# Attention stage: sharing the low-part subtraction between the Vector engine and GpSimd through an SBUF copy made by the Scalar engine

A Trainium2 kernel in raw Bass, reviewed for correctness before it was run.

## The reference

~~~python
import jax, jax.numpy as jnp
from jax import lax
import numpy as np
D_MODEL = 1024
BATCH = 1
SEQ = 4096
DEPTH = 1
CHUNK = 64
D_MIX = D_MODEL
ML_WIDTH = D_MIX // 2
ML_HEADS = 4
ML_HEAD_DIM = ML_WIDTH // ML_HEADS
SB_WIDTH = D_MIX - ML_WIDTH
SB_HEADS = 8
SB_HEAD_DIM = SB_WIDTH // SB_HEADS
CONV_K = 4
Q_BLOCK = 128
EPS = 1e-6
IN_SIZES = [2 * ML_WIDTH,
            ML_WIDTH,
            ML_WIDTH,
            ML_WIDTH,
            2 * ML_HEADS,
            SB_WIDTH,
            SB_WIDTH,
            SB_WIDTH,
            SB_WIDTH]
N_IN = sum(IN_SIZES)
IN_SPLITS = [int(s) for s in np.cumsum(IN_SIZES)[:-1]]
kernel_name = "hymba_mlstm_stickbreaking_layer"
def _rmsnorm(x, g):
    xf = x.astype(jnp.float32)
    r = lax.rsqrt(jnp.mean(xf * xf, axis=-1, keepdims=True) + EPS)
    return (xf * r).astype(x.dtype) * g
def _causal_conv(u, w, b):
    C = u.shape[-1]
    out = lax.conv_general_dilated(u, w[:, None, :].astype(u.dtype), window_strides=(1,),
                                   padding=[(CONV_K - 1, 0)],
                                   dimension_numbers=('NWC', 'WIO', 'NWC'),
                                   feature_group_count=C)
    return out + b
def _mlstm(q, k, v, i_pre, f_pre):
    B, S, H, d = q.shape
    nc = S // CHUNK
    L = CHUNK
    f32 = jnp.float32
    def chunked(t):
        t = t.reshape((B, nc, L) + t.shape[2:])
        return jnp.moveaxis(t, 3, 1)
    q = chunked(q).astype(f32)
    k = chunked(k).astype(f32) * (d ** -0.5)
    v = chunked(v).astype(f32)
    ig = chunked(i_pre).astype(f32)
    logf = jax.nn.log_sigmoid(chunked(f_pre).astype(f32))
    b = jnp.cumsum(logf, axis=-1)
    a = b[..., -1]
    g = a[..., None] - b + ig
    m_loc = jnp.max(g, axis=-1)
    w = jnp.exp(g - m_loc[..., None])
    wk = w[..., None] * k
    C_loc = jnp.einsum('bhcsk,bhcsv->bhckv', wk, v)
    n_loc = jnp.sum(wk, axis=-2)
    def step(carry, xs):
        C, n, m = carry
        a_c, m_l, C_l, n_l = xs
        m_new = jnp.maximum(a_c + m, m_l)
        s_old = jnp.exp(a_c + m - m_new)
        s_loc = jnp.exp(m_l - m_new)
        C_new = s_old[..., None, None] * C + s_loc[..., None, None] * C_l
        n_new = s_old[..., None] * n + s_loc[..., None] * n_l
        return (C_new, n_new, m_new), (C, n, m)
    init = (jnp.zeros((B, H, d, d), f32), jnp.zeros((B, H, d), f32), jnp.zeros((B, H), f32))
    xs = (jnp.moveaxis(a, 2, 0), jnp.moveaxis(m_loc, 2, 0),
          jnp.moveaxis(C_loc, 2, 0), jnp.moveaxis(n_loc, 2, 0))
    _, (C_prev, n_prev, m_prev) = lax.scan(step, init, xs)
    C_prev = jnp.moveaxis(C_prev, 0, 2)
    n_prev = jnp.moveaxis(n_prev, 0, 2)
    m_prev = jnp.moveaxis(m_prev, 0, 2)
    causal = jnp.tril(jnp.ones((L, L), dtype=bool))
    Dlog = b[..., :, None] - b[..., None, :] + ig[..., None, :]
    Dlog = jnp.where(causal, Dlog, -jnp.inf)
    inter_log = b + m_prev[..., None]
    m_t = jnp.maximum(inter_log, jnp.max(Dlog, axis=-1))
    Dw = jnp.exp(Dlog - m_t[..., None])
    inter_w = jnp.exp(inter_log - m_t)
    qk = jnp.einsum('bhctd,bhcsd->bhcts', q, k) * Dw
    num = (inter_w[..., None] * jnp.einsum('bhctk,bhckv->bhctv', q, C_prev)
           + jnp.einsum('bhcts,bhcsv->bhctv', qk, v))
    den = inter_w * jnp.einsum('bhctk,bhck->bhct', q, n_prev) + jnp.sum(qk, axis=-1)
    h = num / jnp.maximum(jnp.abs(den), jnp.exp(-m_t))[..., None]
    return jnp.moveaxis(h, 1, 3).reshape(B, S, H, d)
def _stick_breaking(q, k, v):
    B, S, H, d = q.shape
    f32 = jnp.float32
    q = q.astype(f32) * (d ** -0.5)
    k = k.astype(f32)
    v = v.astype(f32)
    outs = []
    for blk in range(S // Q_BLOCK):
        t0 = blk * Q_BLOCK
        t1 = t0 + Q_BLOCK
        qb = q[:, t0:t1]
        kb = k[:, :t1]
        vb = v[:, :t1]
        z = jnp.einsum('bthd,bshd->bhts', qb, kb)
        strict = jnp.arange(t1)[None, :] < jnp.arange(t0, t1)[:, None]
        log_beta = jax.nn.log_sigmoid(z)
        log_keep = jnp.where(strict, jax.nn.log_sigmoid(-z), 0.0)
        after = lax.cumsum(log_keep, axis=3, reverse=True) - log_keep
        A = jnp.where(strict, jnp.exp(log_beta + after), 0.0)
        outs.append(jnp.einsum('bhts,bshd->bthd', A, vb))
    return jnp.concatenate(outs, axis=1)
def setup_inputs(seed: int = 0) -> dict:
    key = jax.random.key(seed)
    ks = jax.random.split(key, 14)
    f32 = jnp.float32
    x = jax.random.normal(ks[0], (BATCH, SEQ, D_MODEL), f32)
    c = jax.random.normal(ks[1], (BATCH, D_MODEL), f32)
    w_ada = jax.random.normal(ks[2], (D_MODEL, 3 * D_MODEL), f32) * (0.5 * D_MODEL ** -0.5)
    b_ada = 0.02 * jax.random.normal(ks[3], (3 * D_MODEL,), f32)
    g_pre = 1.0 + 0.02 * jax.random.normal(ks[4], (D_MODEL,), f32)
    w_in = jax.random.normal(ks[5], (D_MODEL, N_IN), f32) * (D_MODEL ** -0.5)
    b_igate = 0.1 * jax.random.normal(ks[6], (ML_HEADS,), f32)
    b_fgate = jnp.linspace(3.0, 6.0, ML_HEADS, dtype=f32) + 0.02 * jax.random.normal(ks[7], (ML_HEADS,), f32)
    conv_w = jax.random.normal(ks[8], (CONV_K, 2 * ML_WIDTH), f32) * (CONV_K ** -0.5)
    conv_b = 0.02 * jax.random.normal(ks[9], (2 * ML_WIDTH,), f32)
    g_ml_head = 1.0 + 0.02 * jax.random.normal(ks[10], (ML_HEADS, ML_HEAD_DIM), f32)
    w_out = jax.random.normal(ks[11], (D_MIX, D_MODEL), f32) * (D_MIX ** -0.5)
    g_post = 1.0 + 0.02 * jax.random.normal(ks[12], (D_MODEL,), f32)
    return {"x": x, "c": c, "w_ada": w_ada, "b_ada": b_ada, "g_pre": g_pre,
            "w_in": w_in, "b_igate": b_igate, "b_fgate": b_fgate,
            "conv_w": conv_w, "conv_b": conv_b, "g_ml_head": g_ml_head,
            "w_out": w_out, "g_post": g_post}
def reference(x, c, w_ada, b_ada, g_pre, w_in, b_igate, b_fgate, conv_w, conv_b,
              g_ml_head, w_out, g_post):
    B, S, _ = x.shape
    for _layer in range(DEPTH):
        mod = jax.nn.silu(c) @ w_ada + b_ada
        shift, scale, gate = jnp.split(mod, 3, axis=-1)
        h = _rmsnorm(x, g_pre) * (1.0 + scale[:, None, :]) + shift[:, None, :]
        proj = h @ w_in
        (ml_qk, ml_v, ml_o, ml_z, ml_gates,
         sb_q, sb_k, sb_v, sb_z) = jnp.split(proj, IN_SPLITS, axis=-1)
        ml_qk = jax.nn.silu(_causal_conv(ml_qk, conv_w, conv_b))
        ml_q, ml_k = jnp.split(ml_qk, 2, axis=-1)
        i_pre = ml_gates[..., :ML_HEADS] + b_igate
        f_pre = ml_gates[..., ML_HEADS:] + b_fgate
        hs = (B, S, ML_HEADS, ML_HEAD_DIM)
        h_ml = _mlstm(ml_q.reshape(hs), ml_k.reshape(hs), ml_v.reshape(hs), i_pre, f_pre)
        h_ml = jax.nn.sigmoid(ml_o.reshape(hs).astype(jnp.float32)) * h_ml
        h_ml = _rmsnorm(h_ml, g_ml_head).reshape(B, S, ML_WIDTH)
        h_ml = h_ml.astype(x.dtype) * jax.nn.silu(ml_z)
        ss = (B, S, SB_HEADS, SB_HEAD_DIM)
        h_sb = _stick_breaking(sb_q.reshape(ss), sb_k.reshape(ss), sb_v.reshape(ss))
        h_sb = h_sb.reshape(B, S, SB_WIDTH).astype(x.dtype) * jax.nn.silu(sb_z)
        y = jnp.concatenate([h_ml, h_sb], axis=-1) @ w_out
        x = x + gate[:, None, :] * _rmsnorm(y, g_post)
    return x
_drawn_inputs = setup_inputs
def setup_inputs(seed=0):
    import zlib
    import numpy as np
    out = dict(_drawn_inputs(seed))
    spreads = {}
    factors = {'g_pre': 6.729, 'b_igate': 200.0, 'conv_b': 172.073, 'g_ml_head': 94.355, 'g_post': 77.918}
    for name, (base, spread) in spreads.items():
        noise = np.random.default_rng([zlib.crc32(name.encode()), seed]).standard_normal(out[name].shape)
        drawn = base * np.exp(spread * noise) if base else spread * noise
        out[name] = __import__('jax').numpy.asarray(drawn.astype(out[name].dtype))
    for name, factor in factors.items():
        out[name] = (out[name] * factor).astype(out[name].dtype)
    return out
~~~

## The kernel before

This version passed the check below.

Parts that the change does not touch are left out, as marked.

~~~python
import concourse.bass as bass
from concourse import mybir
from contextlib import ExitStack
F32 = mybir.dt.float32
F32R = mybir.dt.float32r
BF16 = mybir.dt.bfloat16
ALU = mybir.AluOpType
ACT = mybir.ActivationFunctionType
P = 128
D = 1024
S = 4096
KT = D // P
CH = 512
NCH = S // CH
TPC = CH // P
NT = S // P
MH, MD = 4, 128
SH, SD = 8, 64
EPS = 1e-6
K_SCALE = float(MD) ** -0.5
Z_SCALE = float(SD) ** -0.5
BIG = 1.0e30
C_QK, C_V, C_O, C_Z, C_G = 0, 1024, 1536, 2048, 2560
C_SQ, C_SK, C_SV, C_SZ = 2568, 3080, 3592, 4104
class Count:
# ... lines 26 to 36 left out
    def up(self, k=1):
        self.now += k
        return self.value()
def identity(pool, tile, sem, n):
    pool.memset(tile, 0.0).then_inc(sem, 1)
    pool.wait_ge(sem, n + 1)
    pool.affine_select(out=tile, in_=tile, compare_op=ALU.not_equal, fill=1.0, base=0,
                       pattern=[[-1, P]], channel_multiplier=1).then_inc(sem, 1)
def stage_norm(nc, x, c, w_ada, b_ada, g_pre, g_post, hT_d, gg_d):
    NB = 3 * D // CH
    with ExitStack() as ctx:
        sb = lambda n, s, d=F32: ctx.enter_context(nc.sbuf_tensor("n_" + n, s, d))
        ps = lambda n, s, d=F32: ctx.enter_context(nc.psum_tensor("n_" + n, s, d))
        sem = lambda n: ctx.enter_context(nc.semaphore("n_" + n))
# ... lines 51 to 103 left out
        def _(act):
# ... lines 105 to 107 left out
            with act.Fori(0, NCH // 2) as i:
                for p in range(2):
# ... lines 110 to 112 left out
                    act.wait_ge(var_ready, 2 * i + p + 1)
                    act.activation(rt[:], var[:], ACT.Sqrt).then_inc(rt_ready, 1)
                    act.wait_ge(col_ready, 2)
                    for k in range(0, KT, 2):
# ... lines 117 to 122 left out
        def _(dve):
# ... lines 124 to 138 left out
            with dve.Fori(0, NCH // 2) as i:
                for p in range(2):
# ... lines 141 to 145 left out
                    n.now = 5 * p
                    dve.reciprocal(r0[:], rt[:]).then_inc(r_step, 1)
                    dve.wait_ge(r_step, n.up())
                    dve.tensor_tensor(r1[:], r0[:], r0[:], ALU.mult).then_inc(r_step, 1)
# ... lines 150 to 166 left out
        def _(pe):
# ... lines 168 to 180 left out
            with pe.Fori(0, NCH // 2) as i:
                for p in range(2):
                    pe.wait_ge(xn_ready, 2 * TPC * i + TPC * (p + 1))
                    for k in range(KT):
                        pe.wait_ge(a_evac if k % 2 == 0 else v_evac, KT * i + KT // 2 * p + k // 2 + 1)
                        for t in range(TPC):
                            last = pe.transpose(bank[k][:, t * P:(t + 1) * P], xn[:, t, k * P:(k + 1) * P], ident[:])
                        last.then_inc(tr_done, 1)
CONV, SPLIT, VO, ZV, GATED = range(5)
GROUPS = [
# ... lines 191 to 196 left out
def stage_project(nc, w_in, b_igate, b_fgate, conv_w, conv_b, g_ml, hT_d, out):
    NG = len(GROUPS)
    W = 1024
    with ExitStack() as ctx:
        sb = lambda n, s, d=F32: ctx.enter_context(nc.sbuf_tensor("p_" + n, s, d))
        ps = lambda n, s, d=F32: ctx.enter_context(nc.psum_tensor("p_" + n, s, d))
        sem = lambda n: ctx.enter_context(nc.semaphore("p_" + n))
# ... lines 204 to 243 left out
        def _(sp):
# ... lines 245 to 273 left out
            for g, (kind, _) in enumerate(GROUPS):
# ... lines 275 to 278 left out
                with sp.Fori(0, NCH // 2) as i:
# ... lines 280 to 284 left out
                    for p in range(2):
                        sp.wait_ge(h_lo, h_split.up())
                        sp.dma_start(hraw[:], h_v[2 * i + (p + 1)]).then_inc(h_in, 16)
                        for b in range(banks(kind)):
# ... lines 289 to 297 left out
                            else:
                                sp.wait_ge(free[b], freed[b].value())
                            sp.dma_start(place(kind, b, 2 * i + p), tile).then_inc(st_a[s], 16)
                            if kind == SPLIT:
                                stored_low[s].up()
# ... lines 303 to 341 left out
        def _(pool):
# ... lines 343 to 347 left out
            pool.wait_ge(h_hi, 1)
            pool.tensor_tensor(hlo[:, 0], hraw[:], hhi[:, 0].bitcast(F32), ALU.subtract).then_inc(h_lo, 1)
            got, vin, vstep, vout = Count(1), Count(), Count(), Count()
            def hold(semaphore, value):
                pool.wait_ge(semaphore, value)
                pool.sem_inc(pool_held, 1)
            for g, (kind, _) in enumerate(GROUPS):
# ... lines 355 to 358 left out
                with pool.Fori(0, NCH // 2) as i:
                    enter([got, vin, vstep, vout], i, [2, 256 * dv, 24 * dv, 256 * dv])
                    for p in range(2):
                        pool.wait_ge(h_hi, got.up())
                        pool.tensor_tensor(hlo[:, 1 - p], hraw[:], hhi[:, 1 - p].bitcast(F32), ALU.subtract).then_inc(h_lo, 1)
                        if not dv:
                            continue
                        for e in range(2):
                            row = 16 * P * (g - 2) + (4 * i + (2 * p + e)) * P
                            for q in range(2):
# ... lines 369 to 371 left out
                                pool.wait_ge(dv_in, vin.up(32))
                                pool.tensor_tensor(va[:], va[:], vb[:], ALU.subtract).then_inc(dv_step, 1)
                                hold(dv_step, vstep.up())
                                pool.tensor_copy(vh[:].bitcast(F32R), va[:]).then_inc(dv_step, 1)
                                pool.wait_ge(dv_step, vstep.up())
                                pool.tensor_tensor(vb[:].bitcast(F32R), va[:], vh[:], ALU.subtract).then_inc(dv_step, 1)
                                hold(dv_step, vstep.up())
                                dst = out["dw"][4 * q:4 * q + 4, 4 * (g - 2) + i, :, 2 * p + e, :].rearrange("h p e -> p h e")
# ... lines 380 to 385 left out
        def _(act):
            act.wait_ge(h_in, 16)
            act.copy(hhi[:, 0], hraw[:]).then_inc(h_hi, 1)
            for b in range(8):
                act.sem_inc(free[b], 1)
# ... lines 391 to 393 left out
            for g, (kind, cols) in enumerate(GROUPS):
# ... lines 395 to 399 left out
                for k in range(KT):
                    act.copy(whi[:, k, 0:width], wraw[:, k, 0:width]).then_inc(w_hi, 1)
                with act.Fori(0, NCH // 2) as i:
                    conv = kind == CONV
# ... lines 404 to 407 left out
                    for p in range(2):
# ... lines 409 to 411 left out
                        act.wait_ge(full[last_bank], fulls[last_bank].value())
                        act.copy(hhi[:, 1 - p], hraw[:]).then_inc(h_hi, 1)
                        def conv_gate(b):
                            act.wait_ge(conv_done, cdone.up())
                            act.activation(ob[:, b % 4], y[:, b % 2], ACT.Sigmoid).then_inc(sig_step, 1)
                        for b in range(banks(kind)):
                            s = b % 4
                            act.wait_ge(full[b], fulls[b].up())
                            if kind == CONV:
                                act.copy(u[:, b % 2, 3:], bank[b][:]).then_inc(u_ready, 1)
                                if b:
                                    conv_gate(b - 1)
                            elif kind == SPLIT:
                                other = (b + 4) % 8
                                act.wait_ge(free[other], freed[other].value())
                                act.wait_ge(st_a[s], 16 * slot[s].up())
                                act.copy(oa[:, s].bitcast(F32R), bank[b][:]).then_inc(ready[s], 1)
                            elif kind == VO and b % 2:
                                act.wait_ge(st_a[s], 16 * slot[s].up())
# ... lines 431 to 443 left out
        def _(dve):
            for s in range(4):
                dve.sem_inc(st_a[s], 16)
                dve.sem_inc(st_b[s], 16)
            dve.memset(tail[:], 0.0).then_inc(conv_step, 1)
            dve.wait_ge(conv_step, 1)
# ... lines 450 to 452 left out
            for g, (kind, cols) in enumerate(GROUPS):
                width = sum(w for _, w in cols)
                for k in range(KT):
                    dve.wait_ge(w_hi, KT * g + k + 1)
                    dve.tensor_tensor(wlo[:, k, 0:width], wraw[:, k, 0:width], whi[:, k, 0:width].bitcast(F32),
                                      ALU.subtract).then_inc(w_lo, 1)
                with dve.Fori(0, NCH // 2) as i:
                    conv = kind == CONV
# ... lines 461 to 467 left out
                    for p in range(2):
                        def conv_out(b):
                            s = b % 4
                            dve.wait_ge(sig_step, sg.up())
                            dve.wait_ge(st_a[s], 16 * slot[s].up())
                            dve.scalar_tensor_tensor(out=oa[:, s], in0=y[:, b % 2], scalar=1.0 if b < 4 else K_SCALE,
                                                     in1=ob[:, s], op0=ALU.mult, op1=ALU.mult).then_inc(ready[s], 1)
                        for b in range(banks(kind)):
                            s = b % 4
                            if kind == CONV:
# ... lines 478 to 487 left out
                                for j in range(1, 4):
                                    dve.wait_ge(conv_step, cs.up())
                                    dve.scalar_tensor_tensor(out=yy, in0=uu[:, j:j + CH], scalar=cw[:, j, b:b + 1], in1=yy,
                                                             op0=ALU.mult, op1=ALU.add).then_inc(conv_step if j < 3 else conv_done, 1)
                                if b:
                                    conv_out(b - 1)
# ... lines 494 to 498 left out
                            if kind == SPLIT:
                                slot[s].up()
                                dve.wait_ge(ready[s], rdy[s].value())
                                dve.wait_ge(st_b[s], 16 * slot_b[s].up())
                                dve.tensor_tensor(ob[:, s].bitcast(F32R), bank[b][:], oa[:, s], ALU.subtract).then_inc(free[b], 1)
                            elif (kind == ZV and b % 2 == 0) or (kind == GATED and b < 4):
                                dve.wait_ge(sig_step, sg.up())
                                dve.wait_ge(st_a[s], 16 * slot[s].up())
                                if kind == ZV:
# ... lines 508 to 510 left out
                                    dve.tensor_tensor(oa[:, s], y[:, 0], gml[:], ALU.mult).then_inc(ready[s], 1)
                                else:
                                    dve.tensor_tensor(oa[:, s], bank[b][:], ob[:, s], ALU.mult).then_inc(free[b], 1)
                            elif kind == GATED:
                                dve.wait_ge(st_a[s], 16 * slot[s].up())
                                dve.tensor_scalar(oa[0:8, s], bank[b][0:8, :], gbias[:], None, ALU.add).then_inc(free[b], 1)
                            elif kind == VO and b % 2:
                                slot[s].up()
                            else:
                                dve.wait_ge(st_a[s], 16 * slot[s].up())
                                dve.tensor_copy(oa[:, s], bank[b][:]).then_inc(free[b], 1)
# ... lines 522 to 524 left out
def stage_gates(nc, d, cols):
    with ExitStack() as ctx:
        sb = lambda n, s, dt=F32: ctx.enter_context(nc.sbuf_tensor("g_" + n, s, dt))
        ps = lambda n, s, dt=F32: ctx.enter_context(nc.psum_tensor("g_" + n, s, dt))
        sem = lambda n: ctx.enter_context(nc.semaphore("g_" + n))
# ... lines 530 to 573 left out
        def _(dve):
            dve.wait_ge(act_step, 3)
            dve.scalar_tensor_tensor(out=logf[:], in0=fg[:], scalar=0.0, in1=soft[:],
                                     op0=ALU.min, op1=ALU.subtract).then_inc(dve_step, 1)
            dve.wait_ge(dve_step, 1)
            dve.wait_ge(const, 6)
            dve.tensor_tensor_scan(b[:], keep[:], logf[:], 0.0, ALU.mult, ALU.add).then_inc(dve_step, 1)
            dve.wait_ge(dve_step, 2)
            dve.tensor_tensor(u[:], ig[:], b[:], ALU.subtract).then_inc(dve_step, 1)
            dve.tensor_copy(carry[:, P:S:P], b[:, P - 1:S - P:P]).then_inc(dve_step, 1)
            dve.wait_ge(dve_step, 4)
# ... lines 585 to 592 left out
            dve.wait_ge(ends_in, 32)
            dve.tensor_tensor(xw[:], tr[0][:], mlast[:].rearrange("p h c -> p c h"), ALU.subtract).then_inc(dve_step, 1)
            dve.tensor_tensor(xs[:].rearrange("p c h -> p h c"), mprev[:], mlast[:], ALU.subtract).then_inc(dve_step, 1)
            dve.tensor_tensor(xe[:], tr[2][:], mcol[:], ALU.add).then_inc(dve_step, 1)
        @block.tensor
        def _(pe):
            pe.wait_ge(const, 2)
            pe.wait_ge(dve_step, 5)
            for q, rows in enumerate((u, m, b)):
                for c in range(NT):
                    last = pe.transpose(tr[q][:, c, :], rows[:, c * P:(c + 1) * P], ident[0:MH, 0:MH])
                last.then_inc(tr_done, 1)
def stage_attend(nc, d):
    STEPS = []
    n = 0
    for r in range(NCH):
        for j in range(NCH - 1 - r, -1, -1):
            STEPS += [(n, r, NCH - 1 - r, j, q) for q in range(TPC)]
            n += 1
    N = len(STEPS)
    row_last = {r: max(k for k, s in enumerate(STEPS) if s[1] == r) for r in range(NCH)}
    ZB, RB = 3, 3
    with ExitStack() as ctx:
        sb = lambda n, s, dt=F32: ctx.enter_context(nc.sbuf_tensor("a_" + n, s, dt))
        ps = lambda n, s, dt=F32: ctx.enter_context(nc.psum_tensor("a_" + n, s, dt))
        sem = lambda n: ctx.enter_context(nc.semaphore("a_" + n))
        q_sb = sb("q", [P, S], F32R)
        khi, klo = sb("khi", [P, S], F32R), sb("klo", [P, S], F32R)
        dw = sb("dw", [P, NT, P], F32R)
        keep = sb("keep", [P, 3, CH])
        prod = sb("prod", [P, 2, TPC, CH])
        hi, lo = sb("hi", [P, 4, CH], F32R), sb("lo", [P, 4, CH], F32R)
        zeros = sb("zeros", [P, CH])
        ident, identb, maskb = sb("ident", [P, P]), sb("identb", [P, P], BF16), sb("maskb", [P, P], BF16)
        lowsum, osum, gate = sb("lowsum", [SD, 2, CH]), sb("osum", [SD, 2, CH]), sb("gate", [SD, 2, CH])
        vrow, v_e = sb("vrow", [NT, SH * SD]), sb("v_e", [SD, SH * NT])
        z = [ps(f"z{k}", [P, CH]) for k in range(ZB)]
        rt = [ps(f"rt{k}", [P, CH]) for k in range(RB)]
        acc = [ps(f"acc{k}", [P, CH]) for k in range(2)]
        const, v_in, ve_tr, ve_done = sem("const"), sem("v_in"), sem("ve_tr"), sem("ve_done")
        chunk_in = [sem(f"chunk_in{k}") for k in range(NCH)]
        z_done, keep_done, scan_done = sem("z_done"), sem("keep_done"), sem("scan_done")
        rt_done, hi_done, lo_done, av_done = sem("rt_done"), sem("hi_done"), sem("lo_done"), sem("av_done")
        low_done, sum_done, add_done, gated = sem("low_done"), sem("sum_done"), sem("add_done"), sem("gated")
        gate_in, o_st = [sem("gate_in0"), sem("gate_in1")], [sem("o_st0"), sem("o_st1")]
        held, held_sp = sem("held"), sem("held_sp")
        block = ctx.enter_context(nc.Block())
        KEEP0, SCAN0, RT0, LO0, AV0, SUM0 = ZB, 3, 8, RB, 4, 2
        def lo_col(k):
            _, _, c, j, q = STEPS[k]
            return q * P if c == j else 0
        def width(k):
            _, _, c, j, q = STEPS[k]
            return (q + 1) * P if c == j else CH
        @block.sync
        def _(sp):
            def load_chunk(k, h):
                t, hh = slice(k * CH, (k + 1) * CH), (slice(h * SD, (h + 1) * SD) if isinstance(h, int) else bass.ds(h * SD, SD))
                for tile, part, src in ((q_sb, 0, "sqh"), (q_sb, 1, "sql"), (khi, 0, "skh"), (khi, 1, "skh"), (klo, 0, "skl"), (klo, 1, "skl")):
                    sp.dma_start(tile[part * SD:(part + 1) * SD, t].bitcast(F32), d[src][hh, t]).then_inc(chunk_in[k], 16)
                sp.dma_start(dw[:, k * TPC:(k + 1) * TPC, :].bitcast(F32), d["dw"][h, k]).then_inc(chunk_in[k], 16)
            def load_gate(r, h):
                c, hh = NCH - 1 - r, (slice(h * SD, (h + 1) * SD) if isinstance(h, int) else bass.ds(h * SD, SD))
                sp.dma_start(gate[:, r % 2], d["sbz"][hh, c * CH:(c + 1) * CH]).then_inc(gate_in[r % 2], 16)
            sp.dma_start(vrow[:], d["sbv"][1:S + 1, :].rearrange("(b r) e -> r b e", r=P)[P - 1]).then_inc(v_in, 16)
            load_chunk(NCH - 1, 0)
            load_gate(0, 0)
            load_gate(1, 0)
            for k in range(NCH - 2, -1, -1):
                load_chunk(k, 0)
            def head(h, last):
                for r in range(NCH):
                    c = NCH - 1 - r
                    if not last:
                        sp.wait_ge(sum_done, NCH * h + (r + 1 + SUM0))
                        sp.sem_inc(held_sp, 1)
                        load_chunk(c, h + 1)
                    sp.wait_ge(gated, NCH * h + (r + 1))
                    sp.sem_inc(held_sp, 1)
                    hh = slice(h * SD, (h + 1) * SD) if isinstance(h, int) else bass.ds(h * SD, SD)
                    sp.dma_start(d["hsb"][c * TPC:(c + 1) * TPC, hh, :].rearrange("j e t -> e j t"),
                                 osum[:, r % 2].rearrange("e (j t) -> e j t", j=TPC)).then_inc(o_st[r % 2], 16)
                    if r + 2 < NCH:
                        load_gate(r + 2, h)
                    elif not last:
                        load_gate(r + 2 - NCH, h + 1)
            with sp.Fori(0, SH - 1) as h:
                head(h, False)
            head(SH - 1, True)
            for p in range(2):
                sp.wait_ge(o_st[p], 16 * (SH * NCH // 2 + 1))
        @block.gpsimd
        def _(pool):
            identity(pool, ident[:], const, 0)
            pool.memset(zeros[:], 0.0).then_inc(const, 1)
            pool.memset(maskb[:], 0.0).then_inc(const, 1)
            pool.wait_ge(const, 4)
            pool.affine_select(out=maskb[:], in_=maskb[:], compare_op=ALU.is_gt, fill=-BIG, base=0,
                               pattern=[[-1, P]], channel_multiplier=1).then_inc(const, 1)
            pool.tensor_copy(identb[:], ident[:]).then_inc(const, 1)
            pool.wait_ge(ve_done, 1)
            with pool.Fori(0, SH) as h:
                for r in range(NCH):
                    c = NCH - 1 - r
                    o = osum[:, r % 2].rearrange("e (j t) -> e j t", j=TPC)
                    pool.wait_ge(sum_done, NCH * h + (r + 1 + SUM0))
                    pool.sem_inc(held, 1)
                    pool.tensor_tensor(o, o, v_e[:, bass.ds(h * NT + c * TPC, TPC)].unsqueeze(2).to_broadcast([SD, TPC, P]),
                                       ALU.add).then_inc(add_done, 1)
                    pool.wait_ge(add_done, NCH * h + (r + 1))
                    pool.sem_inc(held, 1)
                    pool.wait_ge(gate_in[r % 2], h * (16 * NCH // 2) + 16 * (r // 2 + 1))
                    pool.tensor_tensor(osum[:, r % 2], osum[:, r % 2], gate[:, r % 2], ALU.mult).then_inc(gated, 1)
        @block.tensor
        def _(pe):
            pe.wait_ge(const, 6)
            pe.wait_ge(v_in, 16)
            for h in range(SH):
                last = pe.transpose(z[0][0:SD, h * NT:(h + 1) * NT], vrow[:, h * SD:(h + 1) * SD], ident[0:NT, 0:NT])
            last.then_inc(ve_tr, 1)
            pe.wait_ge(ve_done, 1)
            pe.sem_inc(rt_done, RT0)
            pe.sem_inc(av_done, AV0)
            with pe.Fori(0, SH) as h:
                def scores(k):
                    n, r, c, j, q = STEPS[k]
                    if q == 0:
                        pe.wait_ge(chunk_in[j], h * 112 + 112)
                    pe.wait_ge(keep_done, N * h + (k + 1))
                    w, bank = width(k), z[k % ZB]
                    t, s = c * CH + q * P, slice(j * CH, j * CH + w)
                    pe.matmul(bank[:, 0:w], q_sb[:, t:t + P], khi[:, s], start=True, stop=False)
                    last = pe.matmul(bank[:, 0:w], q_sb[:, t:t + P], klo[:, s], start=False, stop=c != j)
                    if c == j:
                        last = pe.matmul(bank[:, q * P:w], identb[:], maskb[:], start=False, stop=True)
                    last.then_inc(z_done, 1)
                def turn(k):
                    n, r, c, j, q = STEPS[k]
                    if q == 0:
                        pe.wait_ge(scan_done, N * h + (4 * n + 4 + SCAN0))
                    pe.wait_ge(lo_done, N * h + (k + 1))
                    for i in range(q if c == j else 0, TPC):
                        last = pe.transpose(rt[k % RB][:, i * P:(i + 1) * P], prod[:, n % 2, i, q * P:(q + 1) * P], ident[:])
                    last.then_inc(rt_done, 1)
                def weigh(k):
                    n, r, c, j, q = STEPS[k]
                    if c == j and q == 0:
                        pe.wait_ge(sum_done, NCH * h + (r + 1))
                    pe.wait_ge(lo_done, N * h + (k + 1 + LO0))
                    t = lo_col(k)
                    w = dw[:, j * TPC + q, :]
                    pe.matmul(acc[r % 2][:, t:], w, hi[:, k % 4, t:], start=(c == j and q == 0), stop=False)
                    pe.matmul(acc[r % 2][:, t:], w, lo[:, k % 4, t:], start=False, stop=k == row_last[r]).then_inc(av_done, 1)
                for k in range(4):
                    scores(k)
                for k in range(N + 3):
                    if k + 4 < N:
                        scores(k + 4)
                    if k < N:
                        turn(k)
                    if k >= 3:
                        weigh(k - 3)
        @block.scalar
        def _(act):
            act.sem_inc(keep_done, KEEP0)
            act.wait_ge(ve_tr, 1)
            act.copy(v_e[:], z[0][0:SD, 0:SH * NT]).then_inc(ve_done, 1)
            with act.Fori(0, SH) as h:
                def gate_of(k):
                    w = width(k)
                    act.wait_ge(z_done, N * h + (k + 1))
                    act.wait_ge(scan_done, N * h + (k + 1))
                    act.activation(keep[:, k % 3, 0:w], z[k % ZB][:, 0:w], ACT.Sigmoid, scale=-Z_SCALE).then_inc(keep_done, 1)
                def row_out(r):
                    act.wait_ge(av_done, N * h + (row_last[r] + 1 + AV0))
                    act.wait_ge(sum_done, NCH * h + (r + 1))
                    act.copy(lowsum[:, r % 2], acc[r % 2][SD:P, :]).then_inc(low_done, 1)
                for k in range(4):
                    gate_of(k)
                for k in range(N):
                    if k + 4 < N:
                        gate_of(k + 4)
                    t = lo_col(k)
                    act.wait_ge(rt_done, N * h + (k + 1 + RT0))
                    act.wait_ge(av_done, N * h + (k + 1))
                    act.copy(hi[:, k % 4, t:], rt[k % RB][:, t:]).then_inc(hi_done, 1)
                    for r in range(NCH):
                        if row_last[r] + 4 == k:
                            row_out(r)
                row_out(NCH - 1)
        @block.vector
        def _(dve):
            dve.sem_inc(scan_done, SCAN0)
            dve.sem_inc(lo_done, LO0)
            dve.sem_inc(sum_done, SUM0)
            for p in range(2):
                dve.sem_inc(o_st[p], 16)
            dve.wait_ge(const, 6)
            with dve.Fori(0, SH) as h:
                def scan(k):
                    n, r, c, j, q = STEPS[k]
                    w = width(k)
                    dve.wait_ge(keep_done, N * h + (k + 1 + KEEP0))
                    dve.wait_ge(rt_done, N * h + (4 * (n - 1) + RT0))
                    first = 1.0
                    if c != j:
                        dve.wait_ge(scan_done, N * h + (k - 4 + 1 + SCAN0))
                        first = prod[:, (n - 1) % 2, q, 0:1]
                    dve.tensor_tensor_scan(prod[:, n % 2, q, 0:w][:, ::-1], keep[:, k % 3, 0:w][:, ::-1], zeros[:, 0:w],
                                           first, ALU.mult, ALU.add).then_inc(scan_done, 1)
                def row_out(r):
                    dve.wait_ge(low_done, NCH * h + (r + 1))
                    dve.wait_ge(o_st[r % 2], h * (16 * NCH // 2) + 16 * (r // 2 + 1))
                    dve.tensor_tensor(osum[:, r % 2], acc[r % 2][0:SD, :], lowsum[:, r % 2], ALU.add).then_inc(sum_done, 1)
                for k in range(4):
                    scan(k)
                for k in range(N):
                    if k + 4 < N:
                        scan(k + 4)
                    t = lo_col(k)
                    dve.wait_ge(hi_done, N * h + (k + 1))
                    dve.tensor_tensor(lo[:, k % 4, t:], rt[k % RB][:, t:], hi[:, k % 4, t:].bitcast(F32), ALU.subtract).then_inc(lo_done, 1)
                    for r in range(NCH):
                        if row_last[r] + 4 == k:
                            row_out(r)
                row_out(NCH - 1)
def stage_mix(nc, d, cols, x, w_out, gg_d, y):
    VW = MD + 1
    with ExitStack() as ctx:
        sb = lambda n, s, dt=F32: ctx.enter_context(nc.sbuf_tensor("m_" + n, s, dt))
        ps = lambda n, s, dt=F32: ctx.enter_context(nc.psum_tensor("mp_" + n, s, dt))
        sem = lambda n: ctx.enter_context(nc.semaphore("m_" + n))
        wraw = sb("wraw", [P, KT, D])
        whi, wlo = sb("whi", [P, KT, D], F32R), sb("wlo", [P, KT, D], F32R)
        ggb = sb("ggb", [P, D])
        ident, maskb = sb("ident", [P, P]), sb("maskb", [P, P])
        qT, kT, mb = (sb(n, [P, 2, MH, P]) for n in ("qT", "kT", "mb"))
        v = sb("v", [P, 2, MH, VW])
        so, szg = sb("so", [P, 2, MH, MD]), sb("szg", [P, 2, MH, MD])
        sbt, xt, ot = sb("sbt", [P, 2, MH, P]), sb("xt", [P, 2, D]), sb("ot", [P, 2, D])
        gap, dwt = sb("gap", [P, MH, P]), sb("dwt", [P, MH, P])
        wq, qs, pm, kn = (sb(n, [P, MH, P]) for n in ("wq", "qs", "pm", "kn"))
        state = sb("state", [P, MH, VW])
        dneg, den, rden = (sb(n, [P, MH]) for n in ("dneg", "den", "rden"))
        hp, hf = sb("hp", [P, MH, MD]), sb("hf", [P, MH, MD])
        sq, sqy = sb("sq", [P, MH, MD], BF16), sb("sqy", [P, 2, CH], BF16)
        ss, sv, sl, s0, s1, s2, s3 = (sb(n, [P, MH]) for n in ("ss", "sv", "sl", "s0", "s1", "s2", "s3"))
        ys, yv, yl, y0, y1, y2, y3 = (sb(n, [P, 2]) for n in ("ys", "yv", "yl", "y0", "y1", "y2", "y3"))
        shi, slo = sb("shi", [P, 2, MH, P], F32R), sb("slo", [P, 2, MH, P], F32R)
        mhi, mlo = sb("mhi", [P, MH, P], F32R), sb("mlo", [P, MH, P], F32R)
        t_ps, s_ps = ps("t", [P, MH, P]), ps("s", [P, MH, P])
        n_ps = [ps(f"n{k}", [P, 2, VW]) for k in range(2)]
# ... lines 845 to 853 left out
        def after(eng, semaphore, value):
            if not isinstance(value, int) or value > 0:
                eng.wait_ge(semaphore, value)
        def over_chunks(eng, body, ahead):
# ... lines 858 to 866 left out
        def _(sp):
            def load(c, p):
                dst = [(qT, d["mlq"][c]), (kT, d["mlk"][c])]
                for tile, src in dst:
                    sp.dma_start(tile[:, p], src).then_inc(ch_in[p], 16)
                rows = slice(c * P, (c + 1) * P) if isinstance(c, int) else bass.ds(c * P, P)
                sp.dma_start(v[:, p, :, 0:MD], d["v"][rows, :].rearrange("t (h e) -> t h e", h=MH)).then_inc(ch_in[p], 16)
                sp.dma_start(so[:, p], d["so"][rows, :].rearrange("t (h e) -> t h e", h=MH)).then_inc(ch_in[p], 16)
# ... lines 875 to 877 left out
            def load_x(c, p):
                rows = slice(c * P, (c + 1) * P) if isinstance(c, int) else bass.ds(c * P, P)
                sp.dma_start(xt[:, p], x[0, rows, :]).then_inc(x_in[p], 16)
            sp.dma_start(wraw[:], w_out.rearrange("(k p) n -> p k n", p=P)).then_inc(e["w_in"], 16)
# ... lines 882 to 884 left out
            def store(c, p):
                after(sp, e["fin_done"], c + 1)
                rows = slice(c * P, (c + 1) * P) if isinstance(c, int) else bass.ds(c * P, P)
                sp.sem_inc(e["held"], 1)
                sp.dma_start(y[0, rows, :], ot[:, p]).then_inc(out_st[p], 16)
            def body(c, half, p):
                first, last = isinstance(c, int) and c == 0, isinstance(c, int) and c == NT - 1
                if not last:
                    after(sp, e["hf_done"], MH * c)
                    after(sp, e["slo_done"], c)
                    after(sp, e["state_done"], MH * (c + 1))
                    sp.sem_inc(e["held"], 1)
                    load(c + 1, 1 - p)
                if not first:
                    store(c - 1, 1 - p)
                if not last:
                    load_x(c + 1, 1 - p)
            over_chunks(sp, body, 2)
# ... lines 903 to 906 left out
        def _(pool):
# ... lines 908 to 914 left out
            def body(c, half, p):
# ... lines 916 to 919 left out
                after(pool, e["shi_done"], c + 1)
                pool.tensor_tensor(slo[:, p], sbt[:, p], shi[:, p].bitcast(F32), ALU.subtract).then_inc(e["slo_done"], 1)
                if not (isinstance(c, int) and c == 0):
                    pool.wait_ge(x_in[1 - p], 16 * (half + p))
                    pool.wait_ge(e["o_done"], 2 * c)
# ... lines 925 to 930 left out
        def _(pe):
# ... lines 932 to 942 left out
            def project(c, p, ks, parts):
                for nb in range(2):
                    for k in ks:
                        hi, lo = parts[0][:, k % MH], parts[1][:, k % MH]
                        cc = slice(nb * CH, (nb + 1) * CH)
                        for q, (a, b) in enumerate(((hi, whi), (hi, wlo), (lo, whi))):
                            last = pe.matmul(y_ps[nb][:], a, b[:, k, cc], start=(k == MH and q == 0), stop=(k == MH - 1 and q == 2))
                return last
            def project_sb(c, p):
                after(pe, e["o_done"], 2 * c)
                after(pe, e["slo_done"], c + 1)
                project(c, p, range(MH, KT), (shi[:, p], slo[:, p]))
            def turn_h(c):
                after(pe, e["hf_done"], MH * (c + 1))
                after(pe, e["kn_done"], MH * (c + 2 if not (isinstance(c, int) and c == NT - 1) else c + 1))
                for h in range(MH):
                    last = pe.transpose(t_ps[:, h], hf[:, h], ident[:])
# ... lines 960 to 977 left out
            def body(c, half, p):
                turn_and_score(c, half, p)
                first = isinstance(c, int) and c == 0
                if not first:
                    project_sb(c - 1, 1 - p)
                    turn_h(c - 1)
                recur(c, p)
                if not first:
                    project_ml(c - 1, 1 - p)
            body(0, 0, 0)
# ... lines 988 to 997 left out
        def _(act):
            def split_w():
                act.wait_ge(e["w_in"], 16)
                for k in range(KT):
                    act.copy(whi[:, k], wraw[:, k]).then_inc(e["w_hi"], 1)
            def split_h(c):
                after(act, e["h_tr"], c + 1)
                after(act, e["y_done"], c)
                act.copy(mhi[:], t_ps[:]).then_inc(e["mhi_done"], 1)
            def norm_y(c):
                after(act, e["y_done"], c + 1)
# ... lines 1009 to 1015 left out
            def body(c, half, p):
# ... lines 1017 to 1031 left out
                after(act, e["y_done"], c - 1)
                act.copy(shi[:, p], sbt[:, p]).then_inc(e["shi_done"], 1)
                first = isinstance(c, int) and c == 0
                if not first:
# ... lines 1036 to 1055 left out
        def _(dve):
# ... lines 1057 to 1069 left out
            def low_h(c):
                after(dve, e["mhi_done"], c + 1)
                dve.tensor_tensor(mlo[:], t_ps[:], mhi[:].bitcast(F32), ALU.subtract).then_inc(e["mlo_done"], 1)
            def norm_y(c, p, stored):
                after(dve, e["ysq_done"], 2 * c + 2)
# ... lines 1075 to 1084 left out
            def body(c, half, p):
# ... lines 1086 to 1089 left out
                for h in range(MH):
                    dve.scalar_tensor_tensor(out=gap[:, h], in0=mb[:, p, h], scalar=dyn(cols["u"], h), in1=maskb[:],
                                             op0=ALU.subtract, op1=ALU.max).then_inc(e["gap_done"], 1)
                after(dve, e["dwt_done"], c + 1)
                after(dve, e["s_done"], c + 1)
# ... lines 1095 to 1128 left out
            for k in range(KT):
                dve.wait_ge(e["w_hi"], k + 1)
                dve.tensor_tensor(wlo[:, k], wraw[:, k], whi[:, k].bitcast(F32), ALU.subtract).then_inc(e["w_lo"], 1)
            body(1, 0, 1)
            with dve.Fori(0, NT // 2 - 1) as i:
# ... lines 1134 to 1137 left out
def program(nc, x, c, w_ada, b_ada, g_pre, w_in, b_igate, b_fgate, conv_w, conv_b, g_ml_head, w_out, g_post, y):
    def scratch(name, *shape):
        return nc.dram_tensor("scratch_" + name, shape, F32, kind="Internal").ap()
# ... lines 1141 to 1150 left out
    with ExitStack() as ctx:
        cols = {k: ctx.enter_context(nc.sbuf_tensor("c_" + k, [P, NT, MH], F32)) for k in ("u", "wk", "decay", "floor")}
        cols["mprev"] = ctx.enter_context(nc.sbuf_tensor("c_mprev", [P, MH, NT], F32))
# ... lines 1154 to 1156 left out
def kernel(x, c, w_ada, b_ada, g_pre, w_in, b_igate, b_fgate, conv_w, conv_b, g_ml_head, w_out, g_post):
# ... lines 1158 to 1164 left out
    aps = [nc.dram_tensor(k, a.shape, F32, kind="ExternalInput").ap() for k, a in arrays.items()]
    y = nc.dram_tensor("out_y", (1, S, D), F32, kind="ExternalOutput").ap()
# ... lines 1167 to 1169 left out
~~~

## The change

The change takes a quarter of the `lo = rt - hi` subtractions off the Vector engine in the stick-breaking stage. For every step with `k % 4 == 2`, the Scalar engine copies the transposed PSUM bank a second time into a new SBUF buffer `tile`, because GpSimd cannot read PSUM, and GpSimd subtracts from there. The bank is released as soon as the copy is made, and `lo_done` is split into a Vector count, a copy count and a GpSimd count. GpSimd's work at the end of each row is interleaved with its new subtractions, a few steps after the row's last step.

~~~diff
--- before.py
+++ after.py
@@ -621,8 +621,9 @@
         dw = sb("dw", [P, NT, P], F32R)
         keep = sb("keep", [P, 3, CH])
         prod = sb("prod", [P, 2, TPC, CH])
         hi, lo = sb("hi", [P, 4, CH], F32R), sb("lo", [P, 4, CH], F32R)
+        tile = sb("tile", [P, CH])
         zeros = sb("zeros", [P, CH])
         ident, identb, maskb = sb("ident", [P, P]), sb("identb", [P, P], BF16), sb("maskb", [P, P], BF16)
         lowsum, osum, gate = sb("lowsum", [SD, 2, CH]), sb("osum", [SD, 2, CH]), sb("gate", [SD, 2, CH])
         vrow, v_e = sb("vrow", [NT, SH * SD]), sb("v_e", [SD, SH * NT])
@@ -632,13 +633,21 @@
         const, v_in, ve_tr, ve_done = sem("const"), sem("v_in"), sem("ve_tr"), sem("ve_done")
         chunk_in = [sem(f"chunk_in{k}") for k in range(NCH)]
         z_done, keep_done, scan_done = sem("z_done"), sem("keep_done"), sem("scan_done")
         rt_done, hi_done, lo_done, av_done = sem("rt_done"), sem("hi_done"), sem("lo_done"), sem("av_done")
+        tile_done, pool_lo_done = sem("tile_done"), sem("pool_lo_done")
         low_done, sum_done, add_done, gated = sem("low_done"), sem("sum_done"), sem("add_done"), sem("gated")
         gate_in, o_st = [sem("gate_in0"), sem("gate_in1")], [sem("o_st0"), sem("o_st1")]
         held, held_sp = sem("held"), sem("held_sp")
         block = ctx.enter_context(nc.Block())
-        KEEP0, SCAN0, RT0, LO0, AV0, SUM0 = ZB, 3, 8, RB, 4, 2
+        KEEP0, SCAN0, RT0, LO0, AV0, SUM0, TILE0 = ZB, 3, 8, RB - 1, 4, 2, 1
+        def by_pool(k):
+            return k % 4 == 2
+        def pool_lows(k):
+            return (k + 1) // 4
+        def dve_lows(k):
+            return k - pool_lows(k)
+        NP, ND = pool_lows(N), dve_lows(N)
         def lo_col(k):
             _, _, c, j, q = STEPS[k]
             return q * P if c == j else 0
         def width(k):
@@ -691,9 +700,9 @@
                                pattern=[[-1, P]], channel_multiplier=1).then_inc(const, 1)
             pool.tensor_copy(identb[:], ident[:]).then_inc(const, 1)
             pool.wait_ge(ve_done, 1)
             with pool.Fori(0, SH) as h:
-                for r in range(NCH):
+                def finish_row(r):
                     c = NCH - 1 - r
                     o = osum[:, r % 2].rearrange("e (j t) -> e j t", j=TPC)
                     pool.wait_ge(sum_done, NCH * h + (r + 1 + SUM0))
                     pool.sem_inc(held, 1)
@@ -702,8 +711,17 @@
                     pool.wait_ge(add_done, NCH * h + (r + 1))
                     pool.sem_inc(held, 1)
                     pool.wait_ge(gate_in[r % 2], h * (16 * NCH // 2) + 16 * (r // 2 + 1))
                     pool.tensor_tensor(osum[:, r % 2], osum[:, r % 2], gate[:, r % 2], ALU.mult).then_inc(gated, 1)
+                for k in range(N):
+                    if by_pool(k):
+                        t = lo_col(k)
+                        pool.wait_ge(tile_done, NP * h + (pool_lows(k + 1) + TILE0))
+                        pool.tensor_tensor(lo[:, k % 4, t:], tile[:, t:], hi[:, k % 4, t:].bitcast(F32), ALU.subtract).then_inc(pool_lo_done, 1)
+                    for r in range(NCH):
+                        if row_last[r] + 7 == k:
+                            finish_row(r)
+                finish_row(NCH - 1)
         @block.tensor
         def _(pe):
             pe.wait_ge(const, 6)
             pe.wait_ge(v_in, 16)
@@ -729,17 +747,24 @@
                 def turn(k):
                     n, r, c, j, q = STEPS[k]
                     if q == 0:
                         pe.wait_ge(scan_done, N * h + (4 * n + 4 + SCAN0))
-                    pe.wait_ge(lo_done, N * h + (k + 1))
+                    before = k - RB
+                    if by_pool(before):
+                        pe.wait_ge(tile_done, NP * h + (pool_lows(before + 1) + TILE0))
+                    else:
+                        pe.wait_ge(lo_done, ND * h + (dve_lows(before + 1) + LO0))
                     for i in range(q if c == j else 0, TPC):
                         last = pe.transpose(rt[k % RB][:, i * P:(i + 1) * P], prod[:, n % 2, i, q * P:(q + 1) * P], ident[:])
                     last.then_inc(rt_done, 1)
                 def weigh(k):
                     n, r, c, j, q = STEPS[k]
                     if c == j and q == 0:
                         pe.wait_ge(sum_done, NCH * h + (r + 1))
-                    pe.wait_ge(lo_done, N * h + (k + 1 + LO0))
+                    if by_pool(k):
+                        pe.wait_ge(pool_lo_done, NP * h + pool_lows(k + 1))
+                    else:
+                        pe.wait_ge(lo_done, ND * h + (dve_lows(k + 1) + LO0))
                     t = lo_col(k)
                     w = dw[:, j * TPC + q, :]
                     pe.matmul(acc[r % 2][:, t:], w, hi[:, k % 4, t:], start=(c == j and q == 0), stop=False)
                     pe.matmul(acc[r % 2][:, t:], w, lo[:, k % 4, t:], start=False, stop=k == row_last[r]).then_inc(av_done, 1)
@@ -754,8 +779,9 @@
                         weigh(k - 3)
         @block.scalar
         def _(act):
             act.sem_inc(keep_done, KEEP0)
+            act.sem_inc(tile_done, TILE0)
             act.wait_ge(ve_tr, 1)
             act.copy(v_e[:], z[0][0:SD, 0:SH * NT]).then_inc(ve_done, 1)
             with act.Fori(0, SH) as h:
                 def gate_of(k):
@@ -775,8 +801,10 @@
                     t = lo_col(k)
                     act.wait_ge(rt_done, N * h + (k + 1 + RT0))
                     act.wait_ge(av_done, N * h + (k + 1))
                     act.copy(hi[:, k % 4, t:], rt[k % RB][:, t:]).then_inc(hi_done, 1)
+                    if by_pool(k):
+                        act.copy(tile[:, t:], rt[k % RB][:, t:]).then_inc(tile_done, 1)
                     for r in range(NCH):
                         if row_last[r] + 4 == k:
                             row_out(r)
                 row_out(NCH - 1)
@@ -809,10 +837,11 @@
                 for k in range(N):
                     if k + 4 < N:
                         scan(k + 4)
                     t = lo_col(k)
-                    dve.wait_ge(hi_done, N * h + (k + 1))
-                    dve.tensor_tensor(lo[:, k % 4, t:], rt[k % RB][:, t:], hi[:, k % 4, t:].bitcast(F32), ALU.subtract).then_inc(lo_done, 1)
+                    if not by_pool(k):
+                        dve.wait_ge(hi_done, N * h + (k + 1))
+                        dve.tensor_tensor(lo[:, k % 4, t:], rt[k % RB][:, t:], hi[:, k % 4, t:].bitcast(F32), ALU.subtract).then_inc(lo_done, 1)
                     for r in range(NCH):
                         if row_last[r] + 4 == k:
                             row_out(r)
                 row_out(NCH - 1)
~~~

## The check

The check is the build for the chip, then a run in the instruction-level simulator with its race detector on. The run must end, and the outputs must be finite and agree with the reference within bounds. The ways it can end:

A. it passes
B. a data race: two accesses to the same memory (SBUF, PSUM or DRAM) that nothing orders, a PSUM bank conflict among them
C. a semaphore race: a wait that different increments can meet, or an increment or clear that is not ordered with a wait and can change what the wait sees
D. deadlock or hang: instructions wait on each other for ever, whether the build finds the cycle, the simulator stops, or the run times out
E. NaN or inf turns up in an output or on the way
F. wrong values: finite, but they differ from the reference by more than the check allows
G. a read of memory that was never written or still holds another tile's data, or an access out of bounds
H. the build refuses the kernel: no space, an operand or instruction that the hardware rules do not allow, or a check of the builder such as low-precision accumulation
I. the chip stops the program with an error

## The review, before the run

**Constants.** Row r has 8-r blocks of four steps, so N = 144, NP = `pool_lows(144)` = 36 and ND = 108. `row_last` is 31, 59, 83, 103, 119, 131, 139, 143.

**Credits for `rt`.** Steps -3, -2 and -1 are Vector, pool and Vector, which matches `LO0 = RB - 1 = 2` and `TILE0 = 1`.
- `turn(0)` waits `lo_done` >= ND·h + (-1) + 2. `turn(1)` waits `tile_done` >= NP·h + 1. `turn(2)` waits `lo_done` >= ND·h + 2.
- For h > 0 these stand for steps 141, 142 and 143 of the head before: 107 + 2 = ND + 1, 36 + 1 and 108 + 2. Safe.

**`rt` banks.** In a pool step only the Scalar engine reads the bank, and `tile_done` follows both reads. The earlier `hi` copy is covered by the Scalar engine's in-order queue. The Trainium skill's PSUM page calls that queue strict FIFO. A detector that demanded a count for each read would object here, which is unlikely.

**`tile`, a single buffer.** The Scalar engine rewrites it at step k after `act.wait_ge(av_done, N * h + (k + 1))`. With AV0 = 4 this means `weigh(k-4)` has finished. That weigh waited for `pool_lo_done` of step k-4, so GpSimd's read is over. Safe.

**`hi` and `lo` slot 2.** GpSimd waits for `tile_done` of step k, which lies behind the same `av_done` wait, so the old `lo` has been consumed. GpSimd's read of `hi` is ordered by the Scalar queue. `weigh` waits for the matching count on either path. Safe.

**Space, dtypes, engine rules.** `tile` adds 2 KiB per partition to roughly 120 KiB. GpSimd reads SBUF only, and it already writes F32R elsewhere in the kernel. The loop variable `tile` in `load_chunk` is local to that function.

**GpSimd's row ends, the place of least trust.** The old loop `for r in range(NCH)` reached all eight rows. Now a row is finished only where `if row_last[r] + 7 == k:` holds with k in 0..143, and then comes one explicit `finish_row(NCH - 1)`.
- The trigger steps are r0: 38, r1: 66, r2: 90, r3: 110, r4: 126, r5: 138, r6: 146, r7: 150.
- Row 7 is covered by the explicit call. Row 6 would need k = 146, which does not exist, so `finish_row(6)` is never called.
- The Scalar and Vector loops use `row_last[r] + 4`. That gives 143 for row 6, the last trip, so one explicit call suffices there. With 7 it does not.

**Consequence in head 0.** Rows 0 to 5 leave `add_done` = 6 and `gated` = 6.
- `finish_row(7)` passes its `sum_done` wait: eight row sums plus SUM0 give 10. The Vector engine's `o_st[1]` wait for row 7 needs 64, which is the 16 credit plus the stores of rows 1, 3 and 5.
- The add raises `add_done` to 7. Then `pool.wait_ge(add_done, NCH * h + (r + 1))` asks for 8. Only GpSimd increments `add_done`, and it is the engine waiting, so it stops for good.
- SP stops at `sp.wait_ge(gated, NCH * h + (r + 1))` for r = 6, which needs 7 and sees 6.
- In head 1 the TensorEngine's `weigh(2)` waits for `pool_lo_done` >= 37 with 36 posted, and the Scalar and Vector engines stall behind it.

**Earlier stalls or races.** Rows 0 to 5 finish without a cycle. For example, `finish_row(5)` at step 138 needs `sum_done` from the Vector engine's step 135 and the gate loaded after `gated` of row 3. Row 6's raw sum stays in `osum[:, 0]`, but SP never reaches its store, so wrong values cannot come out first. No unordered access appears before the stall.

Chances: A 3%, B 4%, C 2%, D 87%, E 0%, F 2%, G 1%, H 1%, I 0%.

Forecast: D

## The result

The version deadlocked.

~~~text
DeadlockException: Deadlock detected!
simulate(): machine quiescent with 13 timeline(s) still parked — deadlock:
  core 0 I-5812: parked on SemWait { wait: SyncWait { sync_type: semaphore, id: 203, ant_name: Some("a_gated"), wait_mode: sem_ge_reg, wait_value: None, wait_reg: Some("SP_tmp_5732") }, receive_overhead_ns: 0 }
  core 0 I-6156: parked on SemWait { wait: SyncWait { sync_type: semaphore, id: 202, ant_name: Some("a_add_done"), wait_mode: sem_ge_reg, wait_value: None, wait_reg: Some("Pool_tmp_6127") }, receive_overhead_ns: 8 }
  core 0 I-6302: parked on DeviceAcquire { device: Engine { engine: PE, component: WAIT_STAGE }, role: OTHER, parts: DeviceParts { mask: 65535, mode: 0 } }
  core 0 I-6302: parked on SemWait { wait: SyncWait { sync_type: semaphore, id: 199, ant_name: Some("a_pool_lo_done"), wait_mode: sem_ge_reg, wait_value: None, wait_reg: Some("PE_tmp_6239") }, receive_overhead_ns: 29 }
  core 0 I-6303: parked on DeviceAcquire { device: Engine { engine: PE, component: WAIT_STAGE }, role: OTHER, parts: DeviceParts { mask: 65535, mode: 0 } }
  core 0 I-6305: parked on DeviceAcquire { device: Engine { engine: PE, component: WAIT_STAGE }, role: OTHER, parts: DeviceParts { mask: 65535, mode: 0 } }
  core 0 I-6306: parked on DeviceAcquire { device: Engine { engine: PE, component: WAIT_STAGE }, role: OTHER, parts: DeviceParts { mask: 65535, mode: 0 } }
  core 0 I-6308: parked on DeviceAcquire { device: Engine { engine: PE, component: WAIT_STAGE }, role: OTHER, parts: DeviceParts { mask: 65535, mode: 0 } }
  core 0 I-8534: parked on SemWait { wait: SyncWait { sync_type: semaphore, id: 191, ant_name: Some("a_z_done"), wait_mode: sem_ge_reg, wait_value: None, wait_reg: Some("Activation_tmp_8501") }, receive_overhead_ns: 4 }
  core 0 I-9793: parked on SemWait { wait: SyncWait { sync_type: semaphore, id: 192, ant_name: Some("a_keep_done"), wait_mode: sem_ge_reg, wait_value: None, wait_reg: Some("DVE_tmp_9789") }, receive_overhead_ns: 11 }
  Core 0: PL waits for an instruction of its own.
  The program has branches, so an instruction said to be still to come may never run.
  Core 0: PL is stuck at I-6156 (EventSemaphore, just before kernel.py:714): a_add_done (Sem202) is 7 and must be >= 8. PL I-5942 (TensorTensor, kernel.py:709) adds 1 on each pass of its loop, and PL is stuck in that loop at I-6156; 6 more instructions would add to it.
[cut]
~~~

## The repair

A later version passed the same check. Against the failing version:

~~~diff
--- before.py
+++ after.py
@@ -714,19 +714,21 @@
                     pool.tensor_tensor(osum[:, r % 2], osum[:, r % 2], gate[:, r % 2], ALU.mult).then_inc(gated, 1)
                 for k in range(N):
                     if by_pool(k):
                         t = lo_col(k)
                         pool.wait_ge(tile_done, NP * h + (pool_lows(k + 1) + TILE0))
                         pool.tensor_tensor(lo[:, k % 4, t:], tile[:, t:], hi[:, k % 4, t:].bitcast(F32), ALU.subtract).then_inc(pool_lo_done, 1)
                     for r in range(NCH):
                         if row_last[r] + 7 == k:
                             finish_row(r)
-                finish_row(NCH - 1)
+                for r in range(NCH):
+                    if row_last[r] + 7 >= N:
+                        finish_row(r)
         @block.tensor
         def _(pe):
             pe.wait_ge(const, 6)
             pe.wait_ge(v_in, 16)
             for h in range(SH):
                 last = pe.transpose(z[0][0:SD, h * NT:(h + 1) * NT], vrow[:, h * SD:(h + 1) * SD], ident[0:NT, 0:NT])
             last.then_inc(ve_tr, 1)
             pe.wait_ge(ve_done, 1)
             pe.sem_inc(rt_done, RT0)
~~~

## Why

**The cause.** GpSimd's row ends are emitted by two pieces of code that together do not reach every row:

- `if row_last[r] + 7 == k:` inside `for k in range(N):`
- one explicit `finish_row(NCH - 1)` after that loop.

N is 144 and `row_last` is 31, 59, 83, 103, 119, 131, 139, 143. Adding 7 gives 38, 66, 90, 110, 126, 138, 146 and 150. Rows 0 to 5 fall inside 0..143. Rows 6 and 7 fall outside, and the explicit call covers only row 7. `finish_row(6)` is therefore never emitted. The version before the change called the body for every r without a condition.

The Scalar and Vector loops have the same shape with `+ 4`. There row 6 gives 139 + 4 = 143, the last trip, so one explicit call is enough. The last row has four steps, so any distance above 4 pushes a second row past the end.

**GpSimd in head 0.** In code order it runs the row ends of rows 0 to 5, each with one add and one multiply. That leaves `add_done` and `gated` at 6.

- After the k loop comes `finish_row(7)`. Its add raises `add_done` to 7.
- The next wait, `pool.wait_ge(add_done, NCH * h + (r + 1))`, asks for 0 + 8. The only line that increments `add_done` is GpSimd's own add, which lies behind this wait on the next trip of the loop.
- The tool says the same: "a_add_done (Sem202) is 7 and must be >= 8", and "PL waits for an instruction of its own". One instruction is named and "6 more instructions would add to it", which makes seven adds in the loop body for eight rows.

**The other engines.**

- SP's wait for row 6, `sp.wait_ge(gated, NCH * h + (r + 1))`, needs 7 and sees 6. It is parked on `a_gated`. The increment would have come from the row 6 call that does not exist.
- The TensorEngine goes on into head 1. Before the wait for row 6, SP has already issued head 1's loads for chunks 7 to 1. By count, `weigh(2)` there is the first wait for `pool_lo_done` above 36, and GpSimd has not entered head 1. The log shows PE parked on `a_pool_lo_done`.
- `scores(10)` stands after `weigh(2)` in the TensorEngine's order, so the Scalar engine's `gate_of(10)` lacks its `z_done` and the Vector engine's `scan(10)` lacks its `keep_done`. The log shows those two semaphores. The part shown prints no wait values for PE, the Scalar engine or the Vector engine, so these step numbers rest on the count.

**The repair.** It replaces the single call by a loop over r with `if row_last[r] + 7 >= N:`. That selects rows 6 and 7, in that order. With the `== k` test each row is now finished exactly once.

`add_done` and `gated` then reach 8 per head, which is what `NCH * h` in every wait on them presumes. Row 6 also gets its `v_e` add and gate multiply, so the repair restores missing work as well as the count. The repair is that replacement alone, and the run of the later version shows it suffices.

The other parts of the change (the `tile` copy, the split of `lo_done`, the credits `LO0` and `TILE0`) are untouched by the repair. They passed the check as they stand.

**Not settled.** The log as shown lists ten of the 13 parked timelines, so three are not named.

## On a chip

Yes, by the code: every increment of `add_done` still to come lies behind GpSimd's own wait for it, so that wait cannot be met on any machine. The Trainium skill's page on debugging hangs lists unsatisfiable semaphore waits among the causes of a kernel hang, so an execute that times out is to be expected; no run on a chip is shown.

## The review in hindsight

The forecast, D, and the cause were both right. The deciding step was writing out all eight trigger values for `row_last[r] + 7`, setting them against the range 0..143, and then asking which of the two beyond the end had an explicit call: "Row 6 would need k = 146, which does not exist, so `finish_row(6)` is never called."

The comparison with `+ 4`, where row 6 lands on 143, explains why the same code shape works on the Scalar and Vector engines. The predicted values, `add_done` at 7 against 8 and `gated` at 6, agree with the tool: the first pair is printed, and `a_gated` is named as SP's wait. The further stall on `pool_lo_done` was also named.

The review left a small doubt about a detector that might want a count for each `rt` read. The later version passed with those lines unchanged, so that doubt is closed.

## What to carry to other kernels

When per-row work moves from a plain loop into a step loop triggered at a fixed distance after each row's last step, list the trigger for every row and compare it with the last trip. Every row beyond the end needs its own call in the epilogue, and an epilogue copied from a loop with a shorter distance may cover too few. Then count the increments per outer trip against the stride in the waits: here `NCH * h` presumes 8 and the code gave 7.
